# A change to a kernel

A Trainium2 kernel in Tile. Each change is traced through the code before it is run; then its result is given, and at the end why.

## The inputs

From the reference program:

~~~python
D_MODEL = 2048
BATCH = 1
SEQ = 1024
DEPTH = 1
PLE_DIM = 256
ATTN_WIDTH = D_MODEL // 2
POOL_WIDTH = D_MODEL - ATTN_WIDTH
HEAD_DIM = 64
N_HEADS = ATTN_WIDTH // HEAD_DIM
N_KV_HEADS = max(1, N_HEADS // 8)
KV_GROUP = N_HEADS // N_KV_HEADS
WINDOW = 128
BLOCK = WINDOW
POOL_WINDOWS = (2, 4, 8, 16)
N_POOL_GROUPS = len(POOL_WINDOWS)
POOL_GROUP_DIM = POOL_WIDTH // N_POOL_GROUPS
REL_BUCKETS = 32
REL_MAX_DIST = 128
LN_EPS = 1e-5
DEEPNORM_ALPHA = (2.0 * DEPTH) ** 0.25
DEEPNORM_BETA = (8.0 * DEPTH) ** -0.25
Q_COLS = N_HEADS * HEAD_DIM
KV_COLS = N_KV_HEADS * HEAD_DIM
SPLIT_SIZES = (Q_COLS, KV_COLS, KV_COLS, ATTN_WIDTH, POOL_WIDTH, POOL_WIDTH)
SPLIT_POINTS = tuple(int(c) for c in np.cumsum(SPLIT_SIZES)[:-1])
IN_COLS = int(sum(SPLIT_SIZES))
kernel_name = "hymba_swa_sink_pool_deepnorm"
_drawn_inputs = setup_inputs
def setup_inputs(seed: int = 0) -> dict:
    key = jax.random.key(seed)
    ks = jax.random.split(key, 14)
    f32 = jnp.float32
    x = jax.random.normal(ks[0], (BATCH, SEQ, D_MODEL), f32)
    p = jax.random.normal(ks[1], (DEPTH, BATCH, SEQ, PLE_DIM), f32)
    w_in = jax.random.normal(ks[2], (DEPTH, D_MODEL, IN_COLS), f32) * D_MODEL ** -0.5
    b_in = jax.random.normal(ks[3], (DEPTH, IN_COLS), f32) * 0.02
    w_out = jax.random.normal(ks[4], (DEPTH, D_MODEL, D_MODEL), f32) * (D_MODEL ** -0.5 * DEEPNORM_BETA)
    attn_sinks = jax.random.normal(ks[5], (DEPTH, N_HEADS), f32) * 0.5
    rel_bias = jax.random.normal(ks[6], (REL_BUCKETS, N_HEADS), f32) * 0.1
    w_pool = jax.random.normal(ks[7], (DEPTH, N_POOL_GROUPS, POOL_GROUP_DIM, POOL_GROUP_DIM), f32) * POOL_GROUP_DIM ** -0.5
    pool_scale = 1.0 + 0.1 * jax.random.normal(ks[8], (DEPTH, POOL_WIDTH), f32)
    w_ple = jax.random.normal(ks[9], (DEPTH, PLE_DIM, D_MODEL), f32) * PLE_DIM ** -0.5
    w_gate_ple = jax.random.normal(ks[10], (DEPTH, D_MODEL, D_MODEL), f32) * D_MODEL ** -0.5
    ln_gain = 1.0 + 0.02 * jax.random.normal(ks[11], (DEPTH, D_MODEL), f32)
    ln_bias = 0.02 * jax.random.normal(ks[12], (DEPTH, D_MODEL), f32)
    return {"x": x, "p": p, "w_in": w_in, "b_in": b_in, "w_out": w_out,
            "attn_sinks": attn_sinks, "rel_bias": rel_bias, "w_pool": w_pool,
            "pool_scale": pool_scale, "w_ple": w_ple, "w_gate_ple": w_gate_ple,
            "ln_gain": ln_gain, "ln_bias": ln_bias}
def setup_inputs(seed=0):
    import zlib
    import numpy as np
    out = dict(_drawn_inputs(seed))
    spreads = {}
    factors = {'b_in': 8.0,
     'attn_sinks': 61.315,
     'rel_bias': 26.333,
     'pool_scale': 3.58,
     'ln_gain': 8.44,
     'ln_bias': 8.442}
    for name, (base, spread) in spreads.items():
        noise = np.random.default_rng([zlib.crc32(name.encode()), seed]).standard_normal(out[name].shape)
        drawn = base * np.exp(spread * noise) if base else spread * noise
        out[name] = __import__('jax').numpy.asarray(drawn.astype(out[name].dtype))
    for name, factor in factors.items():
        out[name] = (out[name] * factor).astype(out[name].dtype)
    return out
~~~

## The kernel

This version passes the check below. Parts that the changes do not touch are left out, as marked.

~~~python
from contextlib import ExitStack
import numpy as np
import concourse.bass as bass
import concourse.tile as tile
from concourse import mybir
from concourse.masks import make_identity
F32 = mybir.dt.float32
F32R = mybir.dt.float32r
AF = mybir.ActivationFunctionType
ALU = mybir.AluOpType
PSUM = bass.MemoryType.PSUM
DRAM = bass.MemoryType.DRAM
P = 128
T = 512
H = 4 * P
D = 2048
NB = 16
ALPHA = 2.0 ** 0.25
EPS = 1e-5
NEG = -1e30
Q0, KB, VB, GA0, U0, GP0 = 0, 8, 9, 10, 18, 26
C_BIN, C_PS, C_G, C_B, C_SINK, C_HEAD, C_N = 0, 34, 42, 58, 74, 138, 202
UNITS = {"p1": "b11", "p2": "b21", "p6": "t2", "p5": "t1", "p7": "t3", "p3": "b22", "p4": "t4"}
ALONE = ("p1", "p2", "p6", "p5", "p7", "p3", "p4")
BESIDE = ("p1", "p2", "p5", "p6", "p7", "p3", "p4")
PLAIN = ("a11", "a12", "a21", "a22")
BANKS = ("qa", "qb"), ("qa", "qb"), ("sc", "sc")
F1, F2 = 768, 256
RAWS = 5
EARLY = (0, 1, 6, 7)
class Job:
    def __init__(self, w, b0, b1, half, first, done, tokens=2 * T, plain=False, ahead=None):
        self.ahead, self.filled, self.mean, self.wait = ahead, False, False, 4
        self.w, self.b, self.half, self.first, self.done = w, (b0, b1), half, first, done
        self.tokens, self.plain = tokens, plain
class Layer:
    def __init__(self, ctx, tc, x, p, win, wgate, wout, wple, wpool, cst, rel, out):
# ... lines 38 to 54 left out
        self.cst = self.fix.tile([P, C_N], F32, name="cst")
# ... lines 56 to 62 left out
    def pool(self, n, b, ctx=None, **k):
        return (ctx or self.ctx).enter_context(self.tc.tile_pool(name=n, bufs=b, **k))
    def work_pool(self, n, b, ctx):
        return self.pool(n, b, ctx, side="right", reuse_waits="tile")
    def name(self, s):
        self.n += 1
        return f"{s}_{self.n}"
    def tile(self, pool, shape, tag, dt=F32, **k):
        return pool.tile(list(shape), dt, name=self.name(tag), tag=tag, **k)
    def slot(self, dt=F32):
        return self.tile(self.slots, [P, self.slot_n], "s", dt)
    def extra(self, dt=F32):
        return self.tile(self.extras, [P, T], "e", dt)
    def bank(self, tag, bufs, shape=(P, T)):
        return self.tile(self.ps, shape, tag, bufs=bufs)
    def scratch(self, s):
        n = self.name(s)
        return self.dram.tile([P, 2 * T], F32, name=n, tag=n)
    def c(self, i, n=1):
        return self.cst[:, i : i + n]
    def tt(self, out, a, b, op, eng=None):
        return (eng or self.nc.vector).tensor_tensor(out=out, in0=a, in1=b, op=op)
    def ident_act(self, out, a, bias=0.0, scale=1.0):
        self.nc.scalar.activation(out, a, AF.Identity, bias=bias, scale=scale)
    def lo(self, out, a, hi):
        return self.tt(out, a, hi.bitcast(F32), ALU.subtract)
    def mark(self, engine, ins):
        self.latest[engine] = ins.ins
        return ins
    def load(self, out, src):
        self.nc.sync.dma_start(out=out, in_=src)
        return out
    def aside(self, out, src):
        self.nc.gpsimd.dma_start(out=out, in_=src)
    def fetch(self, src, extra=False):
        s = self.extra() if extra else self.slot()
        return self.load(s[:, : src.shape[-1]], src)
    def split(self, src, extra=False):
        n = src.shape[-1]
        hi, lo = ((self.extra if extra else self.slot)(F32R)[:, :n] for _ in range(2))
        self.nc.scalar.copy(out=hi, in_=src)
        self.lo(lo, src, hi)
        return hi, lo
    def after(self, n, fn):
        self.todo.setdefault(self.clock + n, []).append(fn)
    def tick(self):
        self.clock += 1
        for fn in self.todo.pop(self.clock, []):
            fn()
    def later(self, n, fn):
        def run():
            with ExitStack() as ctx:
                for ins in self.latest.values():
                    ctx.enter_context(self.tc.issue_after(ins))
                fn()
        self.after(n, run)
    def drain(self):
        while self.todo:
            self.tick()
    def mm3(self, ps, w, x, start, stop):
        (wh, wl), (xh, xl) = w, x
        mm = self.nc.tensor.matmul
        mm(ps, wh, xh, start=start, stop=False, skip_group_check=True)
        mm(ps, wh, xl, start=False, stop=False, skip_group_check=True)
        return mm(ps, wl, xh, start=False, stop=stop, skip_group_check=True)
    def add(self, *jobs):
        order = PLAIN if jobs[0].plain else ALONE if len(jobs) == 1 else BESIDE
        self.groups.append((jobs, order))
        self.seq += [(j, o) for o in order for j in jobs]
    def feed_raw(self, until=None):
        while self.to_feed:
            job, i = self.to_feed[0]
            if self.ring[-RAWS] not in self.freed and (until is None or (until, 1) in self.ring):
                return
            self.to_feed.pop(0)
            t = self.tile(self.rp, [P, 2 * H], "raw")
            self.raw.setdefault(job, []).append(t)
            self.load(t, job.w[job.b[i], job.half])
            self.ring.append((job, i))
    def three_sums(self, job):
        r0, r1 = self.raw[job]
        a11, a21, a22 = r0[:, :H], r1[:, :H], r1[:, H:]
        s1 = self.s1[job] = self.tile(self.sp, [P, H], "s1")
        self.tt(s1, a21, a22, ALU.add)
        self.tt(a21, a11, a21, ALU.subtract)
        self.tt(a11, s1, a11, ALU.subtract)
    def make_unit(self, i):
# ... lines 150 to 158 left out
        if o in ("p5", "p6"):
            if job not in self.s1:
                self.three_sums(job)
            if job not in self.all_sums:
                self.all_sums.add(job)
                L.tt(a12, a12, a11, ALU.subtract)
        src = {"p1": a11, "p2": a12, "p5": self.s1.get(job), "p6": a11, "p7": a21, "p3": a12, "p4": a22,
               "a11": a11, "a12": a12, "a21": a21, "a22": a22}[o]
        hi, lo = self.tile(self.wp, [P, H], "wh", F32R), self.tile(self.wp, [P, H], "wl", F32R)
        self.unit_latest = [self.copy(hi, src).ins, L.lo(lo, src, hi).ins]
        behind.close()
        self.unit[i] = (hi, lo)
        if o in ("p3", "a12", "p4", "a22"):
            self.freed.add((job, int(o in ("p4", "a22"))))
    def units_to(self, n):
        while self.n_split < min(n, len(self.seq)):
            self.make_unit(self.n_split)
            self.n_split += 1
    def take(self):
        i = self.n_used
        self.n_used += 1
        self.units_to(i + 4)
        return self.unit.pop(i)
    def split_unit(self, u, src):
        hi, lo = self.x_set[u] = tuple(self.tile(self.xp[u], [P, 4, self.F], f"{u}{s}", F32R) for s in "hl")
        i = 0
        for r in src:
            cast = self.split_part(u, i, r)
            i += r.shape[1] if len(r.shape) == 3 else 1
        return cast if src else None
    def split_part(self, u, i, r):
        h, l = (t[:, i : i + r.shape[1]] if len(r.shape) == 3 else t[:, i] for t in self.x_set[u])
        cast = self.copy(h, r)
        self.lo(l, r, h)
        return cast
    def two(self):
        return self.tile(self.twos, [P, 2, self.F], "two")
    def set_from(self, get, F, keep=None, first=None, by=None):
        nc = self.nc
        r = {}
        def fetch(u, part=None):
            h, k = int(u[2]) - 1, 2 * (int(u[1]) - 1)
            if not part:
                r[u] = [self.two() for _ in range(2)]
            for i, t in enumerate(r[u]):
                src = get(h, k + i)
                if part is None:
                    (by or (nc.sync if first else nc.scalar)).dma_start(out=t, in_=src)
                elif i == 0 and part < 2:
                    self.load(t[:, part], src[:, part])
                elif i == 1 and part == 2:
                    self.load(t, src)
        def sub(u, a, b, place):
            out = []
            for k in range(2):
                o = r[place][k] if place else self.two()
                self.tt(o, r[a][k], r[b][k], ALU.subtract)
                if keep:
                    self.load(keep[u][k], o)
                out.append(o)
            r[u] = out
        split = lambda u: self.split_unit(u, r[u])
        def begin():
            self.F = F
            if first:
                first(fetch, r)
                return
            for i, u in enumerate(("b11", "b21", "b12", "b22")):
                self.later(1 + 2 * i, lambda u=u: fetch(u))
        def s0():
            if not first:
                split("b11")
        def s1():
            cast = split("b21")
            if first:
                self.gather_behind.append(cast.ins)
            sub("t1", "b12", "b11", "b11")
        def s2():
            split("t1")
            sub("t2", "b22", "t1", None if keep else "t1")
        def s3():
            split("t2")
            sub("t3", "b22", "b12", "b12")
        def s4():
            split("t3")
            sub("t4", "b21", "t2", "b21")
        return [begin, s0, s1, s2, s3, s4, lambda: split("b22"), lambda: split("t4")]
    def set_kept(self, get, keep):
        r = {}
        def fetch(i):
            if i < 7:
                u = UNITS[BESIDE[i]]
                h, k = int(u[2:] or 1) - 1, 2 * (int(u[1]) - 1)
                r[u] = []
                for n in range(2):
                    src = keep[u][n] if u in keep else get(h, k + n)
                    r[u] += [self.fetch(src[:, m]) for m in range(2)]
        def step(i):
            u = UNITS[BESIDE[i]]
            self.split_unit(u, r.pop(u))
            fetch(i + 2)
        def begin():
            self.F = T
            fetch(0)
            fetch(1)
        return [begin] + [lambda i=i: step(i) for i in range(7)]
    def pool_sums(self, i, m, keep):
        at = [(4 + i, 0), (4 + i, 1), (6 + i, 0), (6 + i, 1)]
        r = []
        def make():
            b11, b12, b21, b22 = r
            self.tt(b11, b12, b11, ALU.subtract)
            self.tt(b12, b22, b12, ALU.subtract)
            self.tt(b22, b22, b11, ALU.subtract)
            self.tt(b21, b21, b22, ALU.subtract)
            for u, t in (("t1", b11), ("t3", b12), ("t2", b22), ("t4", b21)):
                self.aside(keep[u][i][:, m], t)
        self.after(2, lambda: r.extend(self.fetch(self.cc[k][:, m, h * T : h * T + T]) for k, h in at))
        self.later(4, make)
    def set_by_twos(self, get, keep):
        r = {}
        def fetch(i):
            if i < 7:
                u = UNITS[BESIDE[i]]
                h, k = int(u[2:] or 1) - 1, 2 * (int(u[1]) - 1)
                r[u] = [self.load(self.two(), keep[u][n] if u in keep else get(h, k + n)) for n in range(2)]
        def step(i):
            u = UNITS[BESIDE[i]]
            self.split_unit(u, r.pop(u))
            fetch(i + 3)
        def begin():
            self.F = T
            fetch(0)
            self.after(3, lambda: fetch(1))
            self.after(6, lambda: fetch(2))
        return [begin] + [lambda i=i: step(i) for i in range(7)]
    def gather(self, dst, ps, first):
        if first:
            with ExitStack() as behind:
                if self.gather_behind:
                    behind.enter_context(self.tc.issue_after(self.gather_behind.pop()))
                self.mark("ACT", self.nc.scalar.copy(out=dst, in_=ps))
        else:
            self.mark("DVE", self.tt(dst, dst, ps, ALU.add))
    def add_to(self, dst, ps, first):
        self.gather(dst, ps, False)
    def finished(self, job, i, t):
        if job.first is None or job.filled:
            job.done(job.b[i], t)
            return
        self.nc.gpsimd.dma_start(out=t, in_=job.first(job.b[i]), accum_op=ALU.add)
        if job.ahead:
            job.ahead(job.b[i])
        self.later(job.wait, lambda: job.done(job.b[i], t))
    def run_group(self, g, steps=(), then=None, before=None):
        jobs, order = self.groups[g]
        st = {}
        for i, job in enumerate(jobs):
            st[job] = dict(tags=BANKS[i], out=[self.new_part(b) for b in job.b], filled=job.filled)
        for step in steps[:1]:
            step()
        for i, o in enumerate(order):
            if before:
                before(i, 0)
            for step in steps[i + 1 : i + 2]:
                step()
            for n, job in enumerate(jobs):
                if before and n:
                    before(i, n)
                self.product(job, o, st[job])
                self.feed_raw()
                self.tick()
            if then:
                then(i)
    def product(self, job, o, s):
# ... lines 334 to 342 left out
        with self.in_turn("PE"):
            for k in range(4):
                f = slice(k * P, (k + 1) * P)
                mm = self.mm3(ps, (wh[:, f], wl[:, f]), (xh[:, k], xl[:, k]), k == 0 and o in s, k == 3 and mean is None)
        if self.turn.get("PE"):
# ... lines 348 to 366 left out
    def run_plain(self, g):
        nc = self.nc
        (job,), order = self.groups[g]
        for i in range(2):
            ps = self.bank(BANKS[0][i], 2)[:, :F2]
            final = job.mean and i
            for u in range(2):
                wh, wl = self.take()
                for k in range(4):
                    f = slice(k * P, (k + 1) * P)
                    mm = self.mm3(ps, (wh[:, f], wl[:, f]), self.x_plain(4 * u + k), u + k == 0, False)
                if final and not u:
                    t = self.new_part(job.b[i])
                    nc.tensor.matmul(ps, self.ident, t, start=False, stop=False, skip_group_check=True)
                if u:
                    mm = self.less_mean(ps, F1)
                self.mark("PE", mm)
                self.feed_raw()
                if u and final:
                    job.done(job.b[i], ps)
                    nc.vector.tensor_copy(out=t, in_=ps)
                elif u:
                    t = self.new_part(job.b[i])
                    self.add_to(t, ps, False)
                    job.done(job.b[i], t)
                self.tick()
    def k_build(self, g, src):
        nc = self.nc
        s, o = slice(64 * g, 64 * g + 64), slice(64 - 64 * g, 128 - 64 * g)
        if not self.kk:
            self.kk = [self.tile(self.kv, [P, 2 * T], f"k{i}", F32R) for i in "hl"]
        for h in range(2):
            kf = src[h]
            self.ident_act(kf[s], kf[s], self.c(C_BIN + KB)[s])
            kh, kl = (t[:, h * T : h * T + T] for t in self.kk)
            for d in (s, o):
                nc.scalar.copy(out=kh[d], in_=kf[s])
            for d in (s, o):
                self.lo(kl[d], kf[s], kh[s])
    def v_build(self, g, src):
        nc = self.nc
        def build(h):
            vf = src[h]
            ps = self.bank(*((("tr", 1), ("sc", 2))[g and not h]), (P, 4, 2, 64))
            for i in range(4):
                nc.tensor.transpose(ps[:, i].rearrange("p g d -> p (g d)"), vf[:, i * P : (i + 1) * P], self.ident)
            v = self.vv[h] = self.tile(self.kv, [P, 4, P], f"v{h}", F32R)
            nc.scalar.copy(out=v[:, :, 0:64], in_=ps[:, :, g])
            self.lo(v[:, :, 64:128], ps[:, :, g], v[:, :, 0:64])
        for h in src:
            self.ident_act(src[h], src[h], self.c(C_BIN + VB))
            self.after(2 + h * (g == 0), lambda h=h: build(h))
    def queries(self, j, c):
        self.ident_act(c, c, self.b8[:, j : j + 1], 0.125)
        self.load(self.qd[j], c.rearrange("p h t -> p (h t)"))
    def heads(self, h, j):
        nc, g = self.nc, j // 4
        st = self.tile(self.sm, [P, 64], "st")
        mx, neg, sk, den, rec = (st[:, 8 * i : 8 * i + 8] for i in range(5))
        rq, qs, sc, pt, pv, pre, bias = [], [], {}, {}, {}, [], []
        def begin():
            rq.append(self.fetch(self.qd[j][:, h * T : h * T + T]))
            bias.append(self.slot()[:, :T].rearrange("p (e k) -> p e k", e=2))
            self.load(bias[0], self.rel[j])
        def split():
            q = rq[0]
            qs.extend([self.slot(F32R), self.slot(F32R)])
            a, b = slice(0, 64), slice(64, 128)
            nc.scalar.copy(out=qs[0][a, :T], in_=q[a, :T])
            self.lo(qs[0][b, :T], q[a, :T], qs[0][a, :T])
            nc.scalar.copy(out=qs[1][b, :T], in_=q[b, :T])
            self.lo(qs[1][a, :T], q[b, :T], qs[1][b, :T])
        def k0(bq):
            return P if h == 0 and bq == 0 else 0
# ... lines 441 to 453 left out
        def shift(bq):
            f = slice(2 * bq, 2 * bq + 4)
            nc.vector.tensor_scalar(out=neg[:, f], in0=mx[:, f], scalar1=-1.0, scalar2=None, op0=ALU.mult)
            self.tt(sk[:, f], self.c(C_SINK + 8 * j + 2 * bq, 4), neg[:, f], ALU.add)
            nc.scalar.activation(sk[:, f], sk[:, f], AF.Exp)
        def softmax(bq):
            z, h2 = k0(bq), slice(2 * bq, 2 * bq + 2)
            for e in range(2):
                i = 2 * bq + e
                nc.scalar.activation(sc[bq][:, e, z:], sc[bq][:, e, z:], AF.Exp, bias=neg[:, i : i + 1],
                                     accum_out=den[:, i : i + 1])
            self.tt(den[:, h2], den[:, h2], sk[:, h2], ALU.add)
            nc.vector.reciprocal(out=rec[:, h2], in_=den[:, h2])
            old, cur = sc[bq][:, :, 0:P], sc[bq][:, :, P:]
            if z == 0:
                self.tt(cur, old, cur, ALU.add, nc.gpsimd)
        def share(bq):
            cur = sc[bq][:, :, P:]
            for e in range(2):
                i = 2 * bq + e
                nc.scalar.activation(cur[:, e], cur[:, e], AF.Copy, scale=rec[:, i : i + 1])
# ... lines 475 to 525 left out
    def gate_ahead(self, j):
        self.got["ga", j] = [self.fetch(self.pre[j][:, h * T : h * T + T]) for h in range(2)]
    def gate_attn(self, j, c):
        nc = self.nc
        nc.scalar.activation(c, c, AF.Silu, bias=self.c(C_BIN + GA0 + j))
        for h, pre in enumerate(self.got.pop(("ga", j))):
            self.tt(c[:, h], pre, c[:, h], ALU.mult)
        self.aside(self.cc[j // 2][:, j % 2], c.rearrange("p h t -> p (h t)"))
    def gate_pool(self, j, c):
        nc = self.nc
        nc.scalar.activation(c, c, AF.Silu, bias=self.c(C_BIN + GP0 + j))
        self.load(self.sgp[j], c.rearrange("p h t -> p (h t)"))
# ... lines 538 to 583 left out
    def in_turn(self, eng):
        ctx = ExitStack()
        if self.turn.get(eng):
            ctx.enter_context(self.tc.issue_after(self.turn[eng]))
        return ctx
    def copy(self, out, a):
        with self.in_turn("ACT"):
            ins = self.nc.scalar.copy(out=out, in_=a)
        if self.turn.get("ACT"):
            self.turn["ACT"] = ins.ins
        return ins
    def ple_load(self, i):
        self.ple_raw[i] = self.load(self.two(), self.wple[i].rearrange("p (b t) -> p b t", b=2))
    def ple_inputs(self):
        first = self.ple_raw[0] = self.two()
        w = self.wple[0].rearrange("p (b t) -> p b t", b=2)
        self.load(first[:, 0], w[:, 0])
        p = [self.two() for _ in range(2)]
        for h in range(2):
            for k in range(2):
                self.load(p[h][:, k], self.p[h][:, k])
        self.load(first[:, 1], w[:, 1])
        return p
    def ple_begin(self, p):
        part = lambda u, s, dt: self.tile(self.xp[u], [P, 4, T], f"{u}{s}", dt)
# ... lines 609 to 613 left out
        for h in range(2):
            for k in range(2):
                hi, lo = (t[:, 2 * h + k] for t in self.ple_p)
                self.nc.scalar.copy(out=hi, in_=p[h][:, k])
                self.lo(lo, p[h][:, k], hi)
        self.ple_split(1)
    def ple_split(self, n):
        i = EARLY[n]
        raw = self.ple_raw[i // 2][:, i % 2]
        hi, lo = (t[:, n] for t in self.ple_w)
        self.nc.scalar.copy(out=hi, in_=raw)
        self.lo(lo, raw, hi)
    def ple_half(self, n, h, tags):
# ... lines 627 to 634 left out
        for b in range(2):
            out = self.copy(self.ple_out[(2 * n + b) % 4][:, h], ps[b])
        if not n:
            self.turn["ACT"] = out.ins
# ... lines 639 to 641 left out
    def embed_in(self, r=None):
        if not r:
            r = []
            for i in range(4):
                self.after(1 + 2 * i, lambda i=i: r.append(self.fetch(self.p[i // 2][:, i % 2])))
            self.later(9, lambda: self.embed_in(r))
            return
        self.pp = {}
        for h in range(2):
            for k in range(2):
                r_ = r[2 * h + k]
                hi, lo = ((self.extra if 4 * h + 2 * k + i < 6 else self.slot)(F32R)[:, :T] for i in range(2))
                self.nc.scalar.copy(out=hi, in_=r_)
                self.lo(lo, r_, hi)
                self.pp[h, k] = (hi, lo)
    def embed_w(self, i):
        def make(r):
            self.we[i] = [t.rearrange("p (b k m) -> p b k m", b=2, k=2) for t in self.split(r)]
        if i not in EARLY:
            r = self.fetch(self.wple[i // 2][:, (i % 2) * T : (i % 2) * T + T])
            self.later(2, lambda: make(r))
    def embed(self, j, c):
        nc = self.nc
        nc.scalar.activation(c, c, AF.Sigmoid)
        x = self.got.pop(("x", j))
        ple = self.got.pop(("ple", j), None)
        def rest(h):
            if ple:
                ps = ple[h]
            else:
                ps = self.bank("sc", 2)
                for k in range(2):
                    self.mm3(ps, tuple(t[:, j % 2, k] for t in self.we[j // 2]), self.pp[h, k], k == 0, k == 1)
            self.tt(c[:, h], c[:, h], ps, ALU.mult)
            nc.vector.scalar_tensor_tensor(out=c[:, h], in0=x[h], scalar=ALPHA, in1=c[:, h], op0=ALU.mult, op1=ALU.add)
            if h:
                self.load(self.r[j], c.rearrange("p h t -> p (h t)"))
        for h in range(2):
            self.later(1 + 2 * (j % 2) + h, lambda h=h: rest(h))
        if j % 2 and not ple:
            self.after(1, lambda: self.embed_w(j // 2 + 1))
    def embed_ahead(self, j):
        self.got["x", j] = [self.fetch(self.xb(h, j)) for h in range(2)]
        if j // 2 in EARLY:
            self.got["ple", j] = [self.fetch(self.ple[j][:, h * T : h * T + T]) for h in range(2)]
    def xb(self, h, k):
        return self.x[h, k // 2][:, k % 2]
    def centre_weights(self, at, by):
        nc = self.nc
        cells = [(b, h) for b in range(NB) for h in range(2)]
        sums = self.fix.tile([P, 8, NB], F32, name="wsum")
        mean = self.fix.tile([P, 8], F32, name="wmean")
        now = []
        def fetch(b, h):
            now.append(self.load(self.tile(self.cw, [P, H], "cw"), self.wout[b, 0][:, h * H : h * H + H]))
        def add_up(b, h):
            k = now.pop().rearrange("p (k m) -> p k m", k=4)
            nc.vector.reduce_sum(sums[:, 4 * h : 4 * h + 4, b : b + 1], k, axis=mybir.AxisListType.X)
        def take_mean():
            nc.vector.reduce_sum(mean.rearrange("p (k b) -> p k b", b=1), sums, axis=mybir.AxisListType.X)
            nc.vector.tensor_scalar(out=mean, in0=mean, scalar1=1.0 / D, scalar2=None, op0=ALU.mult)
        def centre(b, h):
            w = now.pop()
            k = w.rearrange("p (k m) -> p k m", k=4)
            m = mean[:, 4 * h : 4 * h + 4].rearrange("p (k m) -> p k m", m=1).broadcast_to([P, 4, P])
            self.tt(k, k, m, ALU.subtract)
            self.load(self.wc[b, 0][:, h * H : h * H + H], w)
        for step in (add_up, centre):
            for c in cells:
                self.after(at, lambda c=c: fetch(*c))
                self.later(at + 2, lambda c=c, step=step: step(*c))
                at += by if step is centre and c[0] % 3 else 2
            if step is add_up:
                self.later(at + 1, take_mean)
                at += 2
    def mean_to_subtract(self, total, w, cut):
        nc = self.nc
        nc.gpsimd.memset(w.bitcast(F32), 1.0 / 64)
        self.norm_spread(dict(cut=cut), total, self.ones, total, -1.0 / D)
        h = F1 // 2
        step = self.one["new"]("q")[:, :h]
        self.tt(step, total[:, h:F1], total[:, :h], ALU.subtract)
        self.z, self.w64, self.total = {}, w, total
        a, b = slice(0, 64), slice(64, P)
        zs = [self.tile(self.twos, [P, 2, h], "two", F32R).rearrange("p h t -> p (h t)") for _ in range(2)]
        hi = self.one["new"]("hi")
        for at, src in ((0, total[:, :h]), (h, step), (F1, total[:, F1:])):
            n = src.shape[-1]
            z = self.z[at] = zs[at // F1][:, at % F1 : at % F1 + n]
            nc.scalar.copy(out=hi[b, :n], in_=src[b])
            nc.scalar.copy(out=z[a], in_=src[a])
            self.tt(z[b], src[b], hi[b, :n].bitcast(F32), ALU.subtract)
    def less_mean(self, ps, k):
        return self.nc.tensor.matmul(ps, self.w64, self.z[k], start=False, stop=True, skip_group_check=True)
    def norm_begin(self, n, at, new):
        return dict(n=n, at=at, new=new, d={}, parts=[], cut=[(i, min(i + T, n)) for i in range(0, n, T)])
    def norm_square(self, L, j, d, wait=1):
        L["d"][j] = d
        last = len(L["d"]) == NB
        q = L["new"]("sq" if not L["parts"] else "q")
        self.nc.scalar.activation(q, d, AF.Square)
        if not L["parts"] or (last and not L["at"] == 0):
            L["parts"].append(q)
        else:
            self.later(wait, lambda: self.tt(L["parts"][0], L["parts"][0], q, ALU.add))
    def norm_sums(self, sums, a, first, last):
        for b in range(a.shape[-1] // P):
            self.nc.tensor.matmul(sums[:, b : b + 1], a[:, b * P : (b + 1) * P], self.ones[:, 0:1], start=first and b == 0, stop=last,
                                  skip_group_check=True)
    def norm_spread(self, L, out, w, src, scale=1.0):
        for i, e in L["cut"]:
            ps = self.bank("sc", 2)[:, : e - i]
            self.nc.tensor.matmul(ps, w, src[:, i:e], start=True, stop=True)
            self.nc.scalar.activation(out[:, i:e], ps, AF.Copy, scale=scale)
    def norm_scale(self, L, wait=0):
        nc, n = self.nc, L["n"] // P
        st = self.tile(self.sm, [P, 64], "st")
        var, rstd = st[:, :n], st[:, 32 : 32 + n]
        sums = self.bank("pv", 1, (P, 16))
        for i, a in enumerate(L["parts"]):
            self.norm_sums(sums, a, i == 0, i == len(L["parts"]) - 1)
        nc.vector.tensor_scalar(out=var, in0=sums[:, :n], scalar1=1.0 / D, scalar2=EPS, op0=ALU.mult, op1=ALU.add)
        self.tt(rstd, var, self.mhalf[:, :n], ALU.pow, nc.gpsimd)
        dg = L["new"]("dg")
        if wait:
            for b in range(n):
                f = slice(b * P, b * P + P)
                nc.scalar.activation(dg[:, f], self.ident, AF.Copy, scale=rstd[:, b : b + 1])
        else:
            each = [t.broadcast_to([P, n, P]) for t in (self.ident.rearrange("p (b t) -> p b t", b=1), rstd.rearrange("p (b t) -> p b t", t=1))]
            self.tt(dg[:, : n * P].rearrange("p (b t) -> p b t", b=n), *each, ALU.mult)
        if wait:
            L["a"] = L["parts"][0]
            self.later(wait, lambda: self.norm_spread(L, L["a"], self.ones, dg))
        else:
            L["a"] = self.bank("sc", 2)[:, : L["n"]]
            nc.tensor.matmul(L["a"], self.ones, dg[:, : L["n"]], start=True, stop=True)
    def norm_out(self, L, j):
        d = L["d"].pop(j)
        self.tt(d, d, L["a"], ALU.mult)
        self.ident_act(d, d, self.c(C_B + j), self.c(C_G + j))
        for i, e in L["cut"]:
            h, f = divmod(L["at"] + i, T)
            (self.aside if j < NB - 2 else self.load)(self.out[h, j][:, f : f + e - i], d[:, i:e])
    def norm_out_two(self, L, j, d, other):
        n = L["n"]
        a = L["a"].rearrange("p (o t) -> p o t", o=1).broadcast_to([P, 2, n])
        self.tt(d, d, a, ALU.mult)
        for i, by in enumerate((None, other)):
            g, b = self.c(C_G + j + i), self.c(C_B + j + i)
            if by:
                by.tensor_scalar(out=d[:, i], in0=d[:, i], scalar1=g, scalar2=b, op0=ALU.mult, op1=ALU.add)
            else:
                self.ident_act(d[:, i], d[:, i], b, g)
        h, f = divmod(L["at"], T)
        self.load(self.out[h, j : j + 2, :, f : f + n].rearrange("j p t -> p j t"), d)
    def run(self):
        nc, tc, fix = self.nc, self.tc, self.fix
        self.cw = self.pool("cw", 1)
        warm = self.tile(self.cw, [P, H], "cw", F32R)[:, :256]
        nc.vector.memset(warm.bitcast(F32), 0.0)
        wps = self.bank("tr", 1)[:, :256]
        for i in range(14):
            nc.tensor.matmul(wps, warm[:, :P], warm, start=True, stop=True)
        hid = [self.scratch("h") for _ in range(34)]
        gat = [self.scratch("g") for _ in range(NB)]
        self.qd = [self.scratch("q") for _ in range(8)]
        self.pre = [self.scratch("pre") for _ in range(8)]
        self.sgp = [self.scratch("sgp") for _ in range(8)]
        self.r = [self.scratch("r") for _ in range(NB)]
        self.ple = [self.scratch("ple") for _ in range(NB)]
        self.ple_raw, self.turn = {}, {}
        kvd = {b: self.scratch("kv") for b in (KB, VB)}
        co = [self.scratch("co") for _ in range(NB)]
        self.wc = {(b, 0): self.scratch("wc") for b in range(NB)}
        self.cc = [self.dram.tile([P, 2, 2 * T], F32, name=f"cc{i}", tag=f"cc{i}") for i in range(8)]
        kept = {u: [self.dram.tile([P, 2, T], F32, name=f"{u}{k}", tag=f"{u}{k}") for k in range(2)] for u in ("t1", "t2", "t3", "t4")}
        kept_pool = {u: [self.dram.tile([P, 2, T], F32, name=f"p{u}{k}", tag=f"p{u}{k}") for k in range(2)] for u in ("t1", "t2", "t3", "t4")}
        self.got = {}
        self.diff, self.we, self.kk, self.vv, self.x_set = {}, {}, {}, {}, {}
        win, wgate, wout = self.win, self.wgate, self.wout
        pairs = lambda b, n: [(b + 2 * i, b + 2 * i + 1) for i in range(n)]
        flat = lambda c: c.rearrange("p h t -> p (h t)")
# ... lines 825 to 827 left out
        ga, gp, u = ([(win, *p) for p in pairs(b, 4)] for b in (GA0, GP0, U0))
        rest = [gp[0], u[0], gp[3], u[3], gp[2], u[2], u[1], gp[1]] + [(wgate, *p) for p in pairs(0, 8)] + ga
        def keep(where):
            return lambda b, c: self.load(where[b], flat(c))
        def kept_part(where):
            return lambda b: halves(where[b])
        def finish(b, c):
            if b in (KB, VB):
                self.aside(kvd[b], flat(c))
            else:
                self.queries(b - Q0, c)
        def consume(w):
            def done(b, c):
                if w is wgate:
                    self.embed(b, c)
                elif b >= GP0:
                    self.gate_pool(b - GP0, c)
                elif b >= U0:
                    self.pool_u(b - U0, c)
                else:
                    self.gate_attn(b - GA0, c)
            return done
        def jobs(todo, half, first, done, tokens=2 * T, ahead=None):
            return [Job(w, b0, b1, half, first(w), done(w), tokens, ahead=ahead) for w, b0, b1 in todo]
        s1 = jobs(qkv, 0, lambda w: None, lambda w: keep(hid))
        s2 = jobs(qkv, 1, lambda w: kept_part(hid), lambda w: finish)
        s2 += jobs(rest, 1, lambda w: None, lambda w: keep(store(w)))
        s3 = jobs(rest, 0, lambda w: kept_part(store(w)), consume)
        for j in s3:
            j.wait = 3 if j in s3[-2:] else 4
# ... lines 858 to 864 left out
        for j in s5[-2:]:
            j.filled = True
        s6 = [Job(w, b0, b1, 0, None, lambda b, c: self.second_done(b, c), F2, plain=True) for w, b0, b1 in centred]
        s6[-1].mean = True
        for j in s4[-2:]:
            j.wait = 6
        self.add(*s1[:3])
        self.add(*s1[3:])
        for s in (s2, s3, s4, s5):
            self.add(*s[:2])
            for j in s[2:-2]:
                self.add(j)
            self.add(*s[-2:])
        for j in s6:
            self.add(j)
        n2, n3, n4, n5 = (len(s) - 2 for s in (s2, s3, s4, s5))
        operand, self.xp = {}, {}
        for o in reversed(BESIDE):
            u = UNITS[o]
            operand[u] = ExitStack()
            self.xp[u] = self.pool(f"x_{u}", 1, operand[u], reuse_waits="tile")
        parts, work, over = ExitStack(), ExitStack(), ExitStack()
        pp = self.work_pool("p", 5, parts)
        p1 = self.work_pool("p1", 1, work)
        six = 5 * [pp] + [p1]
        def part_of_six(b):
            six.append(six.pop(0))
            return self.tile(six[-1], [P, 2, T], "part")
        self.new_part = part_of_six
# ... lines 894 to 896 left out
        for job in s1[:3]:
            self.raw[job] = [self.tile(self.rp if job is not s1[2] or i else r1, [P, 2 * H], "raw") for i in range(2)]
# ... lines 899 to 901 left out
        def piece(job, t, f):
            self.load(self.raw[job][t][:, f], job.w[job.b[t], job.half][:, f])
        lo, up, all_ = slice(0, H), slice(H, 2 * H), slice(0, 2 * H)
        def first(fetch, r):
            ple_p = self.ple_inputs()
            fetch("b11", 0)
            piece(s1[0], 0, lo)
            fetch("b11", 1)
            fetch("b11", 2)
            piece(s1[1], 0, lo)
            piece(s1[2], 0, lo)
            piece(s1[0], 1, all_)
            piece(s1[0], 0, up)
            fetch("b21")
            piece(s1[1], 0, up)
            piece(s1[2], 0, up)
# ... lines 918 to 925 left out
            self.ple_half(0, 1, (("qa", 2), ("qa", 2)))
            a, b = r["b11"]
            self.split_unit("b11", [])
            self.split_part("b11", 0, a[:, 0])
            self.units_to(1)
            self.split_part("b11", 1, a[:, 1])
            self.ple_half(1, 0, (("qb", 2), ("qb", 2)))
            self.split_part("b11", 2, b)
            self.units_to(2)
            self.ple_half(1, 1, (("tr", 1), ("pv", 1)))
            self.units_to(3)
            self.turn.pop("ACT")
            self.three_sums(s1[0])
            self.units_to(4)
# ... lines 940 to 942 left out
        def early(*at):
            if at in turn:
                self.ple_half(*turn[at], (("tr", 1), ("pv", 1)))
            elif at == (1, 0):
                self.ple_split(2)
                self.ple_split(3)
        self.run_group(0, steps, before=early)
        self.turn.clear()
        self.ident = fix.tile([P, P], F32, name="ident")
        make_identity(nc, self.ident)
        self.ones = fix.tile([P, P], F32, name="ones")
        nc.gpsimd.memset(self.ones, 1.0)
        self.mhalf = fix.tile([P, 8], F32, name="mhalf")
        nc.gpsimd.memset(self.mhalf, -0.5)
        self.b8 = fix.tile([P, 8], F32, name="b8")
        nc.gpsimd.tensor_scalar(out=self.b8, in0=self.c(C_BIN, 8), scalar1=0.125, scalar2=1.0, op0=ALU.mult, op1=ALU.mult)
        begin, *steps = self.set_from(xs[1], T)
        begin()
# ... lines 961 to 965 left out
        self.new_part = lambda b: self.tile(pp, [P, 2, T], "part")
        self.slots = self.work_pool("slots", 16, work)
        self.kv = self.work_pool("kv", 1, over)
        def build_kv(b, build, group, halves=(0, 1)):
            src = {h: self.slot()[:, :T] for h in halves}
            for h in halves:
                self.aside(src[h], kvd[b][:, h * T : h * T + T])
            self.later(2, lambda: build(group, src))
        t = 9
        self.after(5, lambda: build_kv(KB, self.k_build, 0))
        self.after(6, lambda: build_kv(VB, self.v_build, 0))
        for i in range(16):
            self.after(t - 2 + 9 * i, lambda i=i: self.heads(i % 2, i // 2))
        self.after(t + 63 + 8, lambda: build_kv(KB, self.k_build, 1))
        for h in range(2):
            self.after(t + 63 + 17 + 7 * h, lambda h=h: build_kv(VB, self.v_build, 1, (h,)))
        self.centre_weights(8, 3)
        begin, *steps = self.set_kept(xs[0], kept)
# ... lines 984 to 989 left out
        for i in range(n3):
# ... lines 991 to 994 left out
            if self.groups[g + i + 1][0][0].b[0] == 4 and i < n3 - 2:
                self.after(5, self.embed_in)
                self.after(7, lambda: self.embed_w(2))
            if i == n3 - 2:
                over.close()
# ... lines 1000 to 1004 left out
                for b in s3[-4].b:
                    self.after(1, lambda b=b: self.gate_ahead(b - GA0))
                pooled()
                for n, step in enumerate(make_pooled):
                    self.after(10 + 3 * n, step)
                for n, b in enumerate(b for j in s3[-2:] for b in j.b):
                    self.after(14 + 2 * n, lambda b=b: self.gate_ahead(b - GA0))
            first = self.groups[g + i][0][0]
            if first.w is wgate and first.b[0] in (4, 6, 8, 10):
                self.pool_sums(*divmod(first.b[0] // 2 - 2, 2), kept_pool)
            self.run_group(g + i, () if i else steps)
        g += n3
        half = F1 // 2
        attended, *make_attended = self.set_from(lambda h, k: self.cc[k][:, :, h * half : h * half + half], half)
        csum = []
        p6 = []
        def part_of(b):
            pool = pp
            if p6:
                p6.append(p6.pop(0))
                pool = p6[-1]
            return self.tile(pool, [P, 2, T], "part")
        self.new_part = part_of
        def co_done(b, c):
            self.aside(co[b], flat(c))
            if b == 0:
                csum.append(self.tile(d0, [P, 2 * T], "csum", bufs=1))
                nc.scalar.copy(out=csum[0], in_=flat(c))
            else:
                self.tt(csum[0], csum[0], flat(c), ALU.add)
        self.co_done = co_done
        tail = ExitStack()
        def renew(i):
            u = UNITS[BESIDE[i]]
            operand[u].close()
            self.xp[u] = self.work_pool(f"y_{u}", 1, tail)
            make_attended[i]()
        for i in range(n4):
            if i == 1:
                work.close()
                work = ExitStack()
                self.twos = self.work_pool("twos2", 8, work)
                p6.extend(5 * [pp] + [self.work_pool("p6", 1, work)])
                d0 = self.work_pool("d0", 4, work)
            if i == n4 - 2:
                attended()
            self.run_group(g + i, then=renew if i == n4 - 1 else None)
        g += n4
        pool = lambda n, b: self.pool(n, b, tail, reuse_waits="tile")
        lns, d2 = pool("ln", 1), pool("d2", 6)
        filled, turn = {}, []
        def new_d(b):
            if b in filled:
                return filled[b]
            i = len(turn)
            turn.append(b)
            if i < 4 or i >= 10:
                return self.tile(d0 if i < 4 else d2, [P, 2, half], "d")
            return flat(part_of(b))[:, :F1].rearrange("p (h t) -> p h t", h=2)
        for b in range(4):
            filled[b] = self.tile(d2, [P, 2, half], "d")
        for b in filled:
            self.after(20 + 2 * b, lambda b=b: self.load(flat(filled[b]), co[b][:, :F1]))
        rest_x = []
        for k in range(4):
            self.after(30 + 2 * k, lambda k=k: rest_x.append(self.load(self.two()[:, :, :F2], self.cc[k][:, :, F1:])))
        w64 = self.tile(d0, [P, P], "w64", F32R, bufs=1)
        self.later(9, lambda: self.mean_to_subtract(csum[0], w64, [(0, T), (T, 2 * T)]))
        self.new_part = new_d
        one = self.one = self.norm_begin(F1, 0, lambda kind: self.tile(lns, [P, F1], "sq" if kind == "sq" else "q", F32R if kind == "hi" else F32,
                                                                       bufs=1 if kind == "sq" else 2))
        def first_done(b, c):
            if 4 <= b < 8:
                self.tt(flat(c), flat(c), csum[0][:, :F1], ALU.add)
            self.norm_square(one, b, flat(c))
        self.first_done = first_done
        for i in range(n5):
            self.run_group(g + i)
        g += n5
        hi, lo = ([self.tile(self.xp[u], [P, 4, half], f"{u}{s}", F32R).rearrange("p k t -> p (k t)") for u in ("b11", "b21")] for s in "hl")
        for k in range(4):
            r = rest_x[k]
            f = slice((k % 2) * 2 * F2, (k % 2) * 2 * F2 + 2 * F2)
            h, l = (t[k // 2][:, f].rearrange("p (k t) -> p k t", k=2) for t in (hi, lo))
            nc.scalar.copy(out=h, in_=r)
            self.lo(l, r, h)
        self.x_plain = lambda k: tuple(t[k // 4][:, (k % 4) * F2 : (k % 4) * F2 + F2] for t in (hi, lo))
        cells, self.cells = [], []
        def cell():
            if not cells:
                u = ("t1h", "t1l", "t2h", "t2l")[cell.n]
                t = self.tile(self.xp[u[:2]], [P, 4, half], u).rearrange("p k t -> p (k t)")
                self.cells.append(t)
                cells.extend(t[:, i * F2 : i * F2 + F2] for i in range(6))
                cell.n += 1
            return cells.pop(0)
        cell.n = 0
        d256 = [cell() for _ in range(NB)]
        pair = [self.cells[i // 6][:, i % 6 * F2 : (i % 6 + 2) * F2].rearrange("p (j t) -> p j t", j=2) for i in range(0, NB, 2)]
        for b, t in enumerate(d256):
            self.aside(t, co[b][:, F1:])
        self.new_part = lambda b: d256[b]
        qs = [cell() for _ in range(4)]
        def new(kind):
            if kind == "q":
                qs.append(qs.pop(0))
                return qs[-1]
            return cell()
        two = self.norm_begin(F2, F1, new)
        self.second_done = lambda b, c: self.norm_square(two, b, c)
        self.later(3, lambda: self.norm_scale(one, 2))
        for j in range(NB):
            self.later(6 + 18 * j // 16, lambda j=j: self.norm_out(one, j))
        for i in range(8):
            self.run_plain(g + i)
        self.drain()
        self.norm_scale(two)
        for i, d in enumerate(pair):
            self.norm_out_two(two, 2 * i, d, nc.gpsimd)
        tail.close()
        work.close()
        parts.close()
def _bucket(d):
    large = 16 + (np.log(np.float32(max(d, 1)) / np.float32(16)) / np.float32(np.log(8.0)) * np.float32(16)).astype(np.int32)
    return d if d < 16 else min(int(large), 31)
def _blocks(w):
    return np.ascontiguousarray(w.reshape(2, 8, P, -1, P).transpose(3, 0, 2, 1, 4)).reshape(-1, 2, P, 1024)
def _layout(x, p, w_in, b_in, w_out, attn_sinks, rel_bias, w_pool, pool_scale, w_ple, w_gate_ple, ln_gain, ln_bias):
    a = {}
    a["x"] = x[0].reshape(2, T, 8, 2, P).transpose(0, 2, 4, 3, 1)
    a["p"] = p[0, 0].reshape(2, T, 2, P).transpose(0, 3, 2, 1)
    a["win"] = _blocks(w_in[0])
    a["wgate"] = _blocks(w_gate_ple[0])
    a["wout"] = _blocks(w_out[0])
    a["wple"] = w_ple[0].reshape(2, P, 4, 4, P).transpose(2, 1, 3, 0, 4).reshape(4, P, 1024)
    a["wpool"] = w_pool[0].reshape(2, 2, 2, P, 256).transpose(0, 3, 1, 2, 4).reshape(2, P, 1024)
    head = np.ones((4, 16), np.float32)
    for g in range(4):
        w = 2 << g
        head[g, : w - 1] = [w / (t + 1) for t in range(w - 1)]
    sinks = np.broadcast_to(attn_sinks[0].reshape(8, 1, 2), (8, 4, 2)).reshape(1, 64)
    a["cst"] = np.concatenate([
        b_in[0].reshape(-1, P).T, pool_scale[0].reshape(-1, P).T, ln_gain[0].reshape(-1, P).T,
        ln_bias[0].reshape(-1, P).T, np.broadcast_to(sinks, (P, 64)), np.broadcast_to(head.reshape(1, 64), (P, 64))], axis=1)
    row = np.full((16, 383), NEG, np.float32)
    row[:, 128:256] = rel_bias[[_bucket(d) for d in range(127, -1, -1)]].T
    rel = np.stack([row[:, 127 - q : 383 - q] for q in range(P)])
    a["rel"] = rel.reshape(P, 8, 2, 256).transpose(1, 0, 2, 3)
    return {k: np.ascontiguousarray(v) for k, v in a.items()}
def build(nc, tc, a, out):
    with ExitStack() as ctx:
        Layer(ctx, tc, a["x"], a["p"], a["win"], a["wgate"], a["wout"], a["wple"], a["wpool"], a["cst"], a["rel"], out).run()
def kernel(**inputs):
    import concourse.bacc as _bacc
    from concourse.bass_utils import run_bass_kernel_spmd as _run
    arrays = _layout(**{k: np.asarray(v) for k, v in inputs.items()})
    nc = _bacc.Bacc("TRN2", target_bir_lowering=False, num_devices=1, dynamic_dma_scratch_size=1024)
    a = {k: nc.dram_tensor(f"in_{k}", v.shape, F32, kind="ExternalInput").ap() for k, v in arrays.items()}
    out = nc.dram_tensor("out_0", (2, NB, P, T), F32, kind="ExternalOutput").ap()
    with tile.TileContext(nc) as tc:
        build(nc, tc, a, out)
    r = _run(nc, [{f"in_{k}": v for k, v in arrays.items()}], core_ids=[0])
    o = r.results[0]["out_0"]
    return np.ascontiguousarray(o.transpose(0, 3, 1, 2)).reshape(1, 1024, D)
~~~

## The check

Each version is built for the chip and then run in the instruction-level simulator with its race detector on. The run must end, and the outputs must be finite and agree with the reference within bounds. A version can fail by a data race, a semaphore race, a deadlock, NaN or inf, wrong values, a read of memory that it has not written, or a refusal by the build. The simulator fills memory that was never written with NaN and refuses most reads of bytes that still belong to an earlier tile. Tile gives a tile its slot at its first write; tiles of one tag take their slots in the order in which the code first writes them, while other ready work may be reordered; a deadlock over slots is found when the kernel is built. The race detector takes semaphore waits and drains, with what follows from them, as order. Queue order serves between TensorE's matmuls and transposes, except in the row-tile case below; on another engine it does not order a compute instruction's write after an earlier compute instruction's read, whatever the distance. It also counts as data races, when nothing orders them, two engines on one PSUM bank and 32-partition quadrant, reads included; two matmuls from different row tiles of one tiling mode into one bank and quadrant; and two Pool instructions in which different Q7 cores both read or both write the same 16 partitions, the cores being counted from each operand's start partition. A wait on an engine's compute instruction covers its earlier compute instructions. Most reads of SBUF or PSUM bytes last written under another tensor's name are refused, padding included.

## Change 1, to the kernel above

~~~diff
--- before.py
+++ after.py
@@ -255,8 +255,18 @@
                     r[u] += [self.fetch(src[:, m]) for m in range(2)]
         def step(i):
             u = UNITS[BESIDE[i]]
-            self.split_unit(u, r.pop(u))
-            fetch(i + 2)
+            pieces = r.pop(u)
+            self.split_unit(u, [])
+            for n in range(2):
+                self.split_part(u, n, pieces[n])
+            def rest():
+                for n in range(2, 4):
+                    self.split_part(u, n, pieces[n])
+                fetch(i + 2)
+            if i:
+                self.after(1, rest)
+            else:
+                rest()
         def begin():
             self.F = T
             fetch(0)
@@ -779,7 +789,10 @@
     def norm_out(self, L, j):
         d = L["d"].pop(j)
         self.tt(d, d, L["a"], ALU.mult)
-        self.ident_act(d, d, self.c(C_B + j), self.c(C_G + j))
+        if j % 2:
+            self.nc.gpsimd.tensor_scalar(out=d, in0=d, scalar1=self.c(C_G + j), scalar2=self.c(C_B + j), op0=ALU.mult, op1=ALU.add)
+        else:
+            self.ident_act(d, d, self.c(C_B + j), self.c(C_G + j))
         for i, e in L["cut"]:
             h, f = divmod(L["at"] + i, T)
             (self.aside if j < NB - 2 else self.load)(self.out[h, j][:, f : f + e - i], d[:, i:e])
@@ -1078,16 +1091,22 @@
                 self.tt(flat(c), flat(c), csum[0][:, :F1], ALU.add)
             self.norm_square(one, b, flat(c))
         self.first_done = first_done
+        hi, lo = [], []
+        def last_operand(k):
+            if k % 2 == 0:
+                for t, s in ((hi, "h"), (lo, "l")):
+                    u = ("b11", "b21")[k // 2]
+                    t.append(self.tile(self.xp[u], [P, 4, half], f"{u}{s}", F32R).rearrange("p k t -> p (k t)"))
+            f = slice((k % 2) * 2 * F2, (k % 2) * 2 * F2 + 2 * F2)
+            h, l = (t[k // 2][:, f].rearrange("p (k t) -> p k t", k=2) for t in (hi, lo))
+            nc.scalar.copy(out=h, in_=rest_x[k])
+            self.lo(l, rest_x[k], h)
         for i in range(n5):
+            if i == n5 - 1:
+                for k in range(4):
+                    self.later(5 + 2 * k, lambda k=k: last_operand(k))
             self.run_group(g + i)
         g += n5
-        hi, lo = ([self.tile(self.xp[u], [P, 4, half], f"{u}{s}", F32R).rearrange("p k t -> p (k t)") for u in ("b11", "b21")] for s in "hl")
-        for k in range(4):
-            r = rest_x[k]
-            f = slice((k % 2) * 2 * F2, (k % 2) * 2 * F2 + 2 * F2)
-            h, l = (t[k // 2][:, f].rearrange("p (k t) -> p k t", k=2) for t in (hi, lo))
-            nc.scalar.copy(out=h, in_=r)
-            self.lo(l, r, h)
         self.x_plain = lambda k: tuple(t[k // 4][:, (k % 4) * F2 : (k % 4) * F2 + F2] for t in (hi, lo))
         cells, self.cells = [], []
         def cell():
@@ -1112,9 +1131,9 @@
             return cell()
         two = self.norm_begin(F2, F1, new)
         self.second_done = lambda b, c: self.norm_square(two, b, c)
-        self.later(3, lambda: self.norm_scale(one, 2))
+        self.later(3, lambda: self.norm_scale(one, 3))
         for j in range(NB):
-            self.later(6 + 18 * j // 16, lambda j=j: self.norm_out(one, j))
+            self.later(7 + 17 * j // 16, lambda j=j: self.norm_out(one, j))
         for i in range(8):
             self.run_plain(g + i)
         self.drain()
~~~

### Trace

1. The diff, in order.
   - `set_kept.step`: allocates `x_set[u]` through `split_unit(u, [])`, splits pieces 0 and 1 at once, and moves pieces 2 and 3 and `fetch(i + 2)` into `rest`, run one tick later when i > 0. Touches tag `s` (16 slots) and tags `{u}h`, `{u}l`.
   - `norm_out`: odd j uses a Pool `tensor_scalar` in place of the ACT Identity.
   - Tail of `run`: the split of `rest_x` into `b11`/`b21` moves from after the n5 loop into its last group, at ticks 5, 7, 9, 11. Touches tags `b11h/l`, `b21h/l`.
   - `norm_scale(one, 2)` becomes `(one, 3)`; the `norm_out` calls go to `7 + 17 * j // 16`.

2. `set_kept`, trips by hand. `begin` sets F = T and fetches units 0 and 1. The steps go to the first group of s3, `self.add(*s[:2])`, two jobs in BESIDE order, hence two ticks per trip.
   - Step 0 runs before the loop and calls `rest()` directly, fetching unit 2.
   - Step 1 runs in trip 0 ahead of its products. Its `rest` falls on the tick after the first product, then fetches unit 3. Trip 1's products, the first to read t-unit 1, come later.
   - Step 3, in trip 2, pops unit 3, whose fetch came at trip 0's first tick.
   - Step 6, in trip 5, finishes at that trip's first tick; trip 6 reads it. `fetch(8)` fails `if i < 7` and does nothing.

   Could a product read `x_set[u]` half written? No: `self.tick()` follows every product, so `rest` is traced before the next trip, and Tile then sees writer before reader.

3. Operands of the split parts. Each piece is `s[:, :T]`, two-dimensional, so `split_part` takes `t[:, i]`, and n = 0..3 covers all four blocks of `[P, 4, F]`. `split_unit(u, [])` gives None through `return cast if src else None`; `cast` is never evaluated. `rest` closes over the local `u`, `pieces` and `i` of its own call, so no late binding. `self.F` stays T throughout the group.

4. Does the delay raise the number of live `s` slots, enough for a slot deadlock? Before: after step i, units i+1 and i+2 are held, 8 slots. After: until `rest`, pieces 2 and 3 of unit i and all of unit i+1 are held, 6; once `rest` has split and fetched, units i+1 and i+2, 8. Tick callbacks such as those of `heads` that run ahead of `rest` see no more than 8. The fetch is traced after the reads that free its space. The live count in code order does not grow, so no new slot wait points at later work.

5. Old readers of `x_set[u]`: the tag has one buffer and the allocation point is unchanged, before the group's products of that unit; the previous group's products are already traced. Only half the writes move later. No earlier reader is exposed.

6. `norm_out` on Pool. `d` comes from `new_d`: `d0`, `d2` or a part tile, all SBUF; `L["a"]` is `parts[0]`, the `sq` tile in SBUF. GpSimd cannot touch PSUM, per the Trainium skill's PSUM page, and no PSUM operand is here. The scalars are `[P, 1]` columns of `cst`, as `norm_out_two` hands to `gpsimd`. Arithmetic: d·g + b, equal to Identity with scale C_G and bias C_B.

   Neighbours: the DVE multiply writes `d` first, and the out DMA (`aside` for j < 14, `load` for 14 and 15) reads it after. Both cross to an asynchronous queue or another engine, and Tile makes those semaphores from tracked accesses. All operands start at partition 0, so each Q7 core keeps its own 16 partitions. Closed.

7. The moved operand split: tick numbers. The 16 blocks of `centred` make 8 jobs, so n5 = 6 groups: a pair (14 ticks), four singles (28), a pair (14). `rest_x[k]` is appended at ticks 30, 32, 34, 36. The new callbacks fall at 42 + 5, 7, 9, 11 = 47, 49, 51, 53, all before tick 56 and before `run_plain`. So `rest_x[k]` exists and the lists are complete when `x_plain` is called.

8. Are `b11` and `b21` still read when overwritten? The pair follows BESIDE: p1 (`b11`) before ticks 1 and 2, p2 (`b21`) before ticks 3 and 4. The `b11` tiles are made at tick 5 and `b21` at tick 9. No later product in this group names either: t1, t2, t3, b22, t4 follow. The single buffer is thus released by products already traced; the ACT copy and DVE subtract wait on those PE reads. Those PE products need weight units made earlier by `units_to(i + 4)`, so there is no cycle. `xp` here is the renewed `y_` pool with the same tag and shape `[P, 4, half]`.

9. Bytes: each flat tile has 1536 columns; k = 0 and 1 write 0–511 and 512–1023, and `x_plain` reads up to 3·256 + 256 = 1024. Nothing unwritten is read. `hi` and `lo` are rebound earlier than before: `lo` was also the slice used by `first`, but that was called in `begin()` for group 0, long past. The `rest_x` tiles in `twos2` are merely freed sooner. `split_part`-style naming is not shared here, and `k=k` is bound in the lambda.

10. Timing of the norm. `norm_scale(one, 3)` runs at tick 3 and sets `L["a"]`; `norm_spread` runs at 6; `norm_out` j = 0 at 7, j = 1 at 8, j = 8 at 15, j = 15 at 22. Ticks past 16 are run by `drain`. Could a `norm_out` read the squares before they become the scale? No, the first follows tick 6. `dg` sits in tag `q` one tick longer, but after the last block's square nothing else takes from that tag; group two uses `cell()`. The spread takes `sc` banks while `run_plain` uses `qa`/`qb`, so the shift adds no bank sharing.

11. Left-out lines: `product` and `make_unit` are partly unprinted; the verdict rests on the printed order of calls.

12. Weighing. No step leads to a failure. The riskiest new access is the write of `b11h` during the last group while earlier products may still read the old tile; `self.later(5 + 2 * k, ...)`, set after both p1 products of BESIDE, closes it. Forecast: the version passes.

Verdict before the run: it passes the check (chance of passing: 92 in 100).

### Result

The version passed the check. It also gave the right result on a Trainium2 chip.

## Why change 1 passed

A near version read memory that it had not written, or went out of bounds:

~~~text
RuntimeError: Attempt to read data for sbuf tensor b11h_1423_7151 (id: 1058) accessed memory that's potentially conflicting with
  - b11h_326_1273 (line 71, 
~~~

From that version to this one:

~~~diff
--- before.py
+++ after.py
@@ -264,5 +264,8 @@
                     self.split_part(u, n, pieces[n])
                 fetch(i + 2)
-            self.after(1, rest)
+            if i:
+                self.after(1, rest)
+            else:
+                rest()
         def begin():
             self.F = T
~~~

The easiest place to break is the first unit of `set_kept`. `run_group` runs `for step in steps[:1]` and then, in trip 0, `steps[1]`; no product and no `self.tick()` stands between step 0 and the first p1 product. That product's loop `for k in range(4)` takes `xh[:, k]` and `xl[:, k]`, so all four blocks of `b11h` and `b11l` must be written before it. `if i:` with `else: rest()` writes blocks 2 and 3 at once for i = 0. For i ≥ 1, step i runs one trip ahead, so its delayed `rest` falls on a tick inside trip i − 1, before the products that read that unit.

The near version had only `self.after(1, rest)`. Its first tick follows the first p1 product, so blocks 2 and 3 of the new `b11h` were still unwritten when that product was traced. The message fits: a read of `b11h_1423_7151` meets bytes of the earlier tile `b11h_326_1273`. It does not name the reading instruction; the first p1 product is likely. The deciding rule, that most reads of a tile's bytes not yet rewritten are refused, comes from the check and the message; the order comes from the code. The near version on a chip: not run.

The trace in hindsight. The forecast was right. Step 2 decided it: it records that step 0 "calls `rest()` directly" and that step 1's `rest` comes on the tick after trip 0's first product, one trip before its reader. Recounted, the 14, 28 and 14 ticks, callbacks at 47, 49, 51 and 53, and `norm_out` ticks 7, 8, 15 and 22 all hold. No step's conclusion is proved false; step 2's "t-unit 1" is a slip of name, since `BESIDE[1]` is p2, whose operand is `b21`. Step 12 put the main risk on the `b11h` write in the last group; the near run failed because it lacked the direct call that step 2 had already noted. Step 7's 6 groups and 8 jobs rest partly on left-out lines that define `s5` and `centred`. The pass settles that this schedule meets no slot deadlock from the delayed fetch.

To carry over. When part of an operand's preparation is postponed by a tick, check the first trip separately: a step run before the loop has no tick before its first reader, while later steps run a trip ahead.
